# A change to a kernel

A Trainium2 kernel in Tile. Each change is traced through the code before it is run; then its result is given, and at the end why.

## The inputs

From the reference program:

~~~python
D_MODEL = 1024
BATCH = 1
SEQ = 512
DEPTH = 1
DEC_BATCH = 1
DEC_SEQ = 2048
PAST_LEN = 128
HEAD_DIM = 64
DIFF_HEADS = D_MODEL // (4 * HEAD_DIM)
DIFF_VDIM = 2 * HEAD_DIM
DIFF_WIDTH = DIFF_HEADS * DIFF_VDIM
SWA_HEADS = D_MODEL // (2 * HEAD_DIM)
SWA_KV_HEADS = SWA_HEADS // 4
SWA_GROUP = SWA_HEADS // SWA_KV_HEADS
SWA_WIDTH = SWA_HEADS * HEAD_DIM
MIX_WIDTH = DIFF_WIDTH + SWA_WIDTH
WINDOW = 128
BLOCK = 128
QBLOCK = 128
N_EXPERTS = 16
EXPERT_FF = 1024
CAPACITY_FACTOR = 2
ROPE_THETA = 10000.0
EPS = 1e-6
W_DQ = DIFF_HEADS * 2 * HEAD_DIM
W_DK = DIFF_HEADS * 2 * HEAD_DIM
W_DV = DIFF_WIDTH
W_SQ = SWA_HEADS * HEAD_DIM
W_SK = SWA_KV_HEADS * HEAD_DIM
W_SV = SWA_KV_HEADS * HEAD_DIM
IN_WIDTH = W_DQ + W_DK + W_DV + W_SQ + W_SK + W_SV
kernel_name = "hymba_diff_band_gqa_expert_choice_encoder"
_drawn_inputs = setup_inputs
def setup_inputs(seed: int = 0) -> dict:
    key = jax.random.key(seed)
    ks = jax.random.split(key, 24)
    f32 = jnp.float32
    nrm = lambda k, shape, s: jax.random.normal(k, shape, f32) * s
    gain = lambda k, shape: 1.0 + 0.05 * jax.random.normal(k, shape, f32)
    return {
        "x_prompt": nrm(ks[0], (BATCH, SEQ, D_MODEL), 1.0),
        "x_sample": nrm(ks[1], (DEC_BATCH, DEC_SEQ, D_MODEL), 1.0),
        "attn_norm": gain(ks[2], (DEPTH, D_MODEL)),
        "w_in": nrm(ks[3], (DEPTH, D_MODEL, IN_WIDTH), D_MODEL ** -0.5),
        "diff_q_norm": gain(ks[4], (DEPTH, HEAD_DIM)),
        "diff_k_norm": gain(ks[5], (DEPTH, HEAD_DIM)),
        "lambda_q1": nrm(ks[6], (DEPTH, HEAD_DIM), 0.1),
        "lambda_k1": nrm(ks[7], (DEPTH, HEAD_DIM), 0.1),
        "lambda_q2": nrm(ks[8], (DEPTH, HEAD_DIM), 0.1),
        "lambda_k2": nrm(ks[9], (DEPTH, HEAD_DIM), 0.1),
        "diff_subln": gain(ks[10], (DEPTH, DIFF_VDIM)),
        "swa_q_norm": gain(ks[11], (DEPTH, HEAD_DIM)),
        "swa_k_norm": gain(ks[12], (DEPTH, HEAD_DIM)),
        "swa_sink": nrm(ks[13], (DEPTH, SWA_HEADS), 0.5),
        "w_out": nrm(ks[14], (DEPTH, MIX_WIDTH, D_MODEL), MIX_WIDTH ** -0.5),
        "ffn_norm": gain(ks[15], (DEPTH, D_MODEL)),
        "w_router": nrm(ks[16], (DEPTH, D_MODEL, N_EXPERTS), D_MODEL ** -0.5),
        "w_gate": nrm(ks[17], (DEPTH, N_EXPERTS, D_MODEL, EXPERT_FF), D_MODEL ** -0.5),
        "w_up": nrm(ks[18], (DEPTH, N_EXPERTS, D_MODEL, EXPERT_FF), D_MODEL ** -0.5),
        "w_down": nrm(ks[19], (DEPTH, N_EXPERTS, EXPERT_FF, D_MODEL), EXPERT_FF ** -0.5),
    }
def setup_inputs(seed=0):
    import zlib
    import numpy as np
    out = dict(_drawn_inputs(seed))
    spreads = {}
    factors = {'lambda_q1': 87.24,
     'lambda_k2': 100.924,
     'swa_q_norm': 6.672,
     'swa_k_norm': 8.0,
     'swa_sink': 8.0,
     'lambda_k1': 3.313}
    for name, (base, spread) in spreads.items():
        noise = np.random.default_rng([zlib.crc32(name.encode()), seed]).standard_normal(out[name].shape)
        drawn = base * np.exp(spread * noise) if base else spread * noise
        out[name] = __import__('jax').numpy.asarray(drawn.astype(out[name].dtype))
    for name, factor in factors.items():
        out[name] = (out[name] * factor).astype(out[name].dtype)
    return out
~~~

## The kernel

This version passes the check below. Parts that the changes do not touch are left out, as marked.

~~~python
import math
from contextlib import ExitStack
import concourse.bass as bass
import concourse.tile as tile
from concourse import mybir
from concourse.masks import make_identity
F32 = mybir.dt.float32
F32R = mybir.dt.float32r
BF = mybir.dt.bfloat16
I32 = mybir.dt.int32
AF = mybir.ActivationFunctionType
OP = mybir.AluOpType
AX = mybir.AxisListType.X
PSUM = bass.MemoryType.PSUM
DRAM = bass.MemoryType.DRAM
P = 128
D = 1024
KD = D // P
HD = 64
NS, NP = 16, 4
NB = NS + NP
T = NB * P
HEADS = 4
# ... lines 24 to 27 left out
SCALE = 1.0 / math.sqrt(HD)
# ... lines 29 to 31 left out
class Plan:
    def __init__(s):
        s.ops, s.last, s.readers, s.rings = [], {}, {}, {}
    def listed(s, ring):
        return [] if ring is None else ring if isinstance(ring, list) else [ring]
    def place(s, ring):
        for name, n, key in s.listed(ring):
            s.rings.setdefault(name, []).append((key, []))
    def op(s, turn, engine, length, f, *args, r=(), w=(), ring=None):
        i = len(s.ops)
        deps = {s.last[k] for k in [*r, *w] if k in s.last}
        for k in w:
            deps |= s.readers.pop(k, set())
            s.last[k] = i
        for name, n, key in s.listed(ring):
            keys = s.rings.setdefault(name, [])
            if keys:
                deps |= set(keys[-1][1][:1])
            if len(keys) >= n:
                deps |= set(keys[-n][1])
            keys.append((key, []))
        for k in r:
            s.readers.setdefault(k, set()).add(i)
        for keys in s.rings.values():
            for key, users in keys:
                if key in r or key in w:
                    users.append(i)
        s.ops.append((engine, length, f, args, deps - {i}, turn))
        return i
    def run(s):
        n = len(s.ops)
        after = [[] for _ in range(n)]
        left = [len(o[4]) for o in s.ops]
        for i, o in enumerate(s.ops):
            for d in o[4]:
                after[d].append(i)
        free, wait, ready = {}, {}, [0.0] * n
        for i in range(n):
            if not left[i]:
                wait.setdefault(s.ops[i][0], []).append(i)
        order = []
        for _ in range(n):
            best = None
            for e, c in wait.items():
                if c:
                    t = max(free.get(e, 0.0), min(ready[i] for i in c))
                    turn, i = min((s.ops[i][5], i) for i in c if ready[i] <= t)
                    if best is None or (t, turn, i) < best[:3]:
                        best = t, turn, i, e
            t, _, i, e = best
            wait[e].remove(i)
            order.append((t, i))
            end = free[e] = t + s.ops[i][1]
            for j in after[i]:
                lat = 0.0 if s.ops[j][0] == e else 0.2 if e == "pe" else 0.1
                ready[j] = max(ready[j], end + lat)
                left[j] -= 1
                if not left[j]:
                    wait.setdefault(s.ops[j][0], []).append(j)
        for t, i in sorted(order):
            s.ops[i][2](*s.ops[i][3])
def hybrid_encoder_kernel(tc, a, out_s, out_p):
    nc = tc.nc
    ctx = ExitStack()
    def pool(stack, name, bufs=1, space=None, side=None):
        if space is DRAM:
            return stack.enter_context(tc.tile_pool(name=name, bufs=bufs, space=space))
        kw = {} if space is None else {"space": space}
        if side is not None:
            kw["side"] = side
        return stack.enter_context(tc.tile_pool(name=name, bufs=bufs, reuse_waits="tile", **kw))
    with ctx:
# ... lines 104 to 107 left out
        q_d = dram.tile([HEADS, 2, P, T], F32, name="q_d")
        k_d = dram.tile([HEADS, 2, P, T], F32, name="k_d")
# ... lines 110 to 114 left out
        rstd_all = keep.tile([P, NB], F32, name="rstd_all")
        epsx_all = keep.tile([P, NB], F32, name="epsx_all")
        attn_g = cst.tile([P, KD], F32, name="attn_g")
        ident = cst.tile([P, P], F32, name="ident")
# ... lines 119 to 121 left out
        subln8 = cst.tile([P, 2 * HD], F32, name="subln8")
# ... lines 123 to 133 left out
        def split_w(hi, lo, raw, gain=None):
            if gain is None:
                nc.scalar.activation(hi, raw, AF.Copy)
                nc.vector.tensor_sub(lo, raw, hi.bitcast(F32))
            else:
                nc.scalar.activation(hi, raw, AF.Copy, scale=gain)
                nc.vector.scalar_tensor_tensor(lo, raw, gain, hi.bitcast(F32), op0=OP.mult, op1=OP.subtract)
        def mm3(out, xh, xl, wh, wl, start, stop):
            nc.tensor.matmul(out, xh, wh, start=start, stop=False)
            nc.tensor.matmul(out, xh, wl, start=False, stop=False)
            nc.tensor.matmul(out, xl, wh, start=False, stop=stop)
        def posblk(b):
# ... lines 146 to 153 stand in the diff
            wk = pool(st, "wkA", 2)
            first = ExitStack()
            wr = pool(first, "wrA", 2, side="right")
            xtp = pool(first, "xtA", 3, side="right")
            ps = pool(st, "psA", 2, PSUM)
            ps1 = pool(st, "psA1", 1, PSUM)
            def load_xr(b):
                xr = xrp.tile([P, KD, P], F32, name="xr")
                nc.sync.dma_start(xr, a["xT"][b])
                return xr
            def x_tiles(p=None):
                return [(p or xsp).tile([P, KD, P], F32R, name=f"x{c}", bufs=1 if p else 2) for c in "hl"]
            def split_x(xr, eng=nc.vector, p=None):
                xh, xl = x_tiles(p)
                nc.scalar.activation(xh, xr, AF.Copy)
# ... lines 169 to 187 left out
            def load_cs():
                cs = []
                for i in range(2):
                    t = xtp.tile([P, NS, HD], F32, name="cs", tag="xtok")
                    nc.sync.dma_start(t, a["cos_sin"][:, i])
                    cs.append(t)
                return cs
            def load_g(name):
                return bcast_row(wk.tile([P, HD], F32, name="grow"), a[name], HD)
            def rope_table(cs, g, i, eng=nc.vector):
                gc = one.tile([P, NS, HD], F32, name=f"gc{i}")
                gs = one.tile([P, NS, HD], F32, name=f"gs{i}")
                eng.tensor_mul(gc, cs[0], g[:, None, :].to_broadcast([P, NS, HD]))
# ... lines 201 to 203 left out
            def squares(z, n):
                sq = wk.tile([P, 512], F32, name="sq")
                nc.scalar.activation(sq[:, :n], z, AF.Square)
                return sq
            def rope_1(z, G, tab, b, sq_first=True, eng=nc.gpsimd):
                n = G * HD
                if sq_first:
                    sq = squares(z, n)
                gc, gs = tab
                pb = posblk(b)
                t1 = (wk.tile([P, 512], F32, name="t1") if G == 8 else smp.tile([P, P], F32, name="t1k", bufs=2))
                t2 = wk.tile([P, 512], F32, name="t2")
                nc.vector.tensor_tensor(t1[:, :n].rearrange("p (g d) -> p g d", d=HD),
                                        z.rearrange("p (g d) -> p g d", d=HD),
                                        gc[:, pb, None, :].to_broadcast([P, G, HD]), op=OP.mult)
# ... lines 219 to 223 left out
                if not sq_first:
                    sq = squares(z, n)
                return t1, sq, G, b
            def rope_2(r):
                t1, sq, G, b = r
                n = G * HD
                ss = wk.tile([P, 8], F32, name="ss")
                nc.vector.tensor_reduce(ss[:, :G], sq[:, :n].rearrange("p (g d) -> p g d", d=HD), axis=AX, op=OP.add)
                nc.vector.tensor_scalar(ss[:, :G], ss[:, :G], 1.0 / HD, epsx_all[:, b:b + 1], op0=OP.mult, op1=OP.add)
# ... lines 233 to 237 left out
            def rope_b(r, eng=nc.vector):
                t1, f, G = r
                v = t1[:, :G * HD].rearrange("p (g d) -> p g d", d=HD)
                eng.tensor_tensor(v, v, f[:, :G, None].to_broadcast([P, G, HD]), op=OP.mult)
            def split_pairs(pk, q, n):
                for h in range(n):
                    nc.tensor.transpose(pk[:, h, :], q[:, h * P:(h + 1) * P], ident)
                hl = wk.tile([P, HEADS, 2, P], F32R, name="hl")
                nc.scalar.activation(hl[:, :n, 0, :], pk[:, :n], AF.Copy)
                nc.vector.tensor_sub(hl[:, :n, 1, :], pk[:, :n], hl[:, :n, 0, :].bitcast(F32))
                return hl
            def store_pairs(dst, q, b):
                pk = ps1.tile([P, HEADS, P], F32, name="pk", tag="pk")
                hl = split_pairs(pk, q, HEADS)
                nc.sync.dma_start(dst[:, :, :, b * P:(b + 1) * P].rearrange("h s p t -> p (h s) t"),
                                  hl.rearrange("p h s t -> p (h s) t").bitcast(F32))
            def zt(tag="z"):
                return ps.tile([P, 512], F32, name=tag, tag=tag)
            def mm_k(z, xhl, w, k, n=512):
                mm3(z, xhl[0][:, k, :], xhl[1][:, k, :], w[0][k][:, :n], w[1][k][:, :n], k == 0, k == KD - 1)
            def proj(z, xhl, w, n=512, at=None):
                for k in range(KD):
                    mm_k(z, xhl, w, k, n)
                    if at is not None:
                        at(k)
# ... lines 263 to 269 left out
            raws.append(load_w(a["w_in"][0], 1, True))
            xr[2] = load_xr(2)
            nc.vector.memset(nhalf, -0.5)
            make_identity(nc, ident)
# ... lines 274 to 279 left out
            Z, R, X = {}, {}, {}
            W = [new_w(wp0, "w0")]
            X[0] = split_x(xr[0])
            for k in range(KD):
                split_k(W[0], raws[k // 4][:, k % 4, :], k)
                if k == 1:
                    X[1] = split_x(xr[1])
            for b in range(2):
                Z[b, 0] = zt()
            for k in range(KD):
                for b in range(2):
                    mm_k(Z[b, 0], X[b], W[0], k)
# ... lines 292 to 294 left out
            raws.append(load_w(a["w_in"][1], 1, True))
            xt = load_xtok(0)
            xr[3] = load_xr(3)
            X[2] = split_x(xr[2], nc.gpsimd, xtp)
            W.append(new_w(wp1, "w1"))
            Z[2, 0] = zt("bt")
            proj(Z[2, 0], X[2], W[0])
            def rope_now(b, c):
                R[b, c] = rope_1(Z[b, c], 8, tabs[c], b, True, nc.vector)
            def norm_now(b, c):
                R[b, c] = rope_2(R[b, c])
                rope_b(R[b, c])
# ... lines 307 to 316 left out
            tabs.append(rope_table(cs, gs[1], 1))
            rope_b(R[0, 0])
            for b in range(2):
                Z[b, 1] = zt()
            for k in range(KD):
                for b in range(2):
                    mm_k(Z[b, 1], X[b], W[1], k)
# ... lines 324 to 335 left out
            X[3] = split_x(xr[3])
            xr[4] = load_xr(4)
            R[0, 1] = rope_2(R[0, 1])
            Z[2, 1] = zt("bt")
            def at_2(k):
                if k == 2:
                    store_pairs(q_d, R[2, 0][0], 2)
                    rope_b(R[0, 1])
# ... lines 344 to 346 left out
            proj(Z[2, 1], X[2], W[1], 512, at_2)
# ... lines 348 to 352 left out
            wv = new_w(wpv, "wv")
            def consts_1():
# ... lines 355 to 360 left out
                bcast_row(subln8, a["diff_subln"], 2 * HD)
                lam = one.tile([P, 4, HD], F32, name="lam", tag="misc")
                for i, n in enumerate(("q1", "k1", "q2", "k2")):
                    bcast_row(lam[:, i], a["lambda_" + n], HD)
# ... lines 365 to 375 left out
            RING = 4
            SQ, SV, SM, RK, RQ, M8, PS, PT, PO, BO = ({} for _ in range(10))
            for b in range(3, NB):
                end = b == NB - 1
                def at_q(k):
                    if b in (4, 5) and k % 2:
                        split_k(wv, raws[b - 4][:, k // 2, :], 4 * (b - 4) + k // 2)
# ... lines 383 to 387 left out
                    if k == 5:
                        rope_b(R[b - 1, 1])
                def at_k(k):
                    if k == 2:
                        store_pairs(k_d, R[b - 1, 1][0], b - 1)
                    if k == 6:
                        rope_b(R[b, 0])
                if b == 3:
                    raws = [load_w(a["w_in"][2], h, True) for h in range(2)]
                Z[b, 0] = zt()
                proj(Z[b, 0], X[b], W[0], 512, at_q)
                R[b, 0] = rope_a(Z[b, 0], 8, tabs[0], b)
                nxt = (b + 1) % NB
                X[nxt] = split_x(xr[nxt])
                if end:
                    wq = new_w(wp0, "w0")
# ... lines 404 to 410 left out
                if b + 2 < NB:
                    xt = load_xtok(b + 2)
                Z[b, 1] = zt()
                proj(Z[b, 1], X[b], W[1], 512, at_k)
                R[b, 1] = rope_a(Z[b, 1], 8, tabs[1], b)
                xr[(b + 2) % NB] = load_xr((b + 2) % NB)
                if b == NB - 3:
                    raws = [load_w(a["w_in"][3], h) for h in range(2)]
                if b == NB - 2:
                    cs = load_cs()
                    g_q, g_k = load_g("swa_q_norm"), load_g("swa_k_norm")
                if b == 8:
                    lam = consts_1()
                if b == 10:
                    consts_2(lam)
            w1 = wp1.tile([P, 2 * KD * 512], F32R, name="w1")
            t = w1[:, :2 * KD * 256].rearrange("p (s k n) -> p s k n", s=2, k=KD)
            wkv = [[t[:, s, k] for k in range(KD)] for s in range(2)]
# ... lines 429 to 436 stand in the diff
            proj(z0, X[0], wv, 512, lambda k: store_pairs(q_d, R[NB - 1, 0][0], NB - 1) if k == 7 else None)
            for k in range(KD):
                split_k(wkv, kv_raw[:, k, :], k)
            rope_b(R[NB - 1, 1])
            tab_k = rope_table(cs, g_k, 1)
            values(0, z0)
            first.close()
            smp = pool(st, "smA", 1, side="right")
            ptp = pool(st, "ptA", 2, side="right")
            mask3 = smp.tile([P, 3 * P], F32, name="mask3")
            nc.vector.memset(mask3[:, P:2 * P], 0.0)
            nc.vector.tensor_scalar(mask3[:, 0:P], jp_i, 0.0, NEG, op0=OP.is_lt, op1=OP.mult)
            nc.vector.tensor_scalar(mask3[:, 2 * P:], jp_i, 0.0, NEG, op0=OP.is_gt, op1=OP.mult)
            def store_k(b):
                t1, f, G = RK[b]
                kd = smp.tile([P, 2, 2, HD], F32, name="kd", bufs=2)
                nc.vector.tensor_tensor(kd, t1.rearrange("p (g d) -> p g d", d=HD)[:, :, None].to_broadcast([P, 2, 2, HD]),
# ... lines 454 to 469 stand in the diff
            def store_qi(b, i):
                half = [slice(r * HD, (r + 1) * HD) for r in range(2)]
                if i == 0:
                    pk = PS[b] = ps1.tile([P, HEADS, P], F32, name="pk", tag="pk")
                    for p in range(HEADS):
                        nc.tensor.transpose(pk[:, p, :], RQ[b][0][:, p * P:(p + 1) * P], ident)
                elif i == 1:
                    SQ[b] = sq2 if b % 2 else smp.tile([P, HEADS, 2, P], F32R, name="sqs", bufs=1)
                    for r in range(2):
                        nc.scalar.activation(SQ[b][half[r], :, r], PS[b][half[r]], AF.Copy)
                else:
                    qs, pk = SQ[b], PS.pop(b)
                    for r in range(2):
                        nc.vector.tensor_sub(qs[half[1 - r], :, r], pk[half[r]], qs[half[r], :, r].bitcast(F32))
                    SQ[b] = qs.rearrange("p h r t -> p (h r) t")
            def window(b):
                first, last = (0, NS - 1) if b < NS else (NS, NB - 1)
                lo_b, hi_b = max(b - 1, first), min(b + 1, last)
                return lo_b, hi_b - lo_b + 1
            def band_s(b, h):
                lo_b, nk = window(b)
                keys = slice(lo_b % RING * P, (lo_b % RING + nk) * P)
                w = nk * P
                g = h // 4
                s = PS[b, h] = ps.tile([P, 3 * P], F32, name="bs")
                nc.tensor.matmul(s[:, :w], SQ[b][:, h, :], skT[:, g, 0, keys], start=True, stop=False)
                nc.tensor.matmul(s[:, :w], SQ[b][:, h, :], skT[:, g, 1, keys], start=False, stop=True)
            def band_m(b, h):
# ... lines 498 to 500 left out
                if h == 0:
                    M8[b] = wk.tile([P, 5, 8], F32, name="m8")
                s = PS.pop((b, h))
                sm = SM[b, h] = smp.tile([P, 3 * P], F32, name="sm", bufs=7)
                nc.vector.tensor_tensor_reduce(sm[:, :w], s[:, :w], mask3[:, m0:m0 + w], scale=1.0,
                                               scalar=NEG, op0=OP.add, op1=OP.max, accum_out=M8[b][:, 4, h:h + 1])
            def band_p(b, c):
                m8 = M8[b]
                hs = slice(2 * c, 2 * c + 2)
                nc.vector.scalar_tensor_tensor(m8[:, 0, hs], m8[:, 4, hs], -SCALE, nsink[:, hs], op0=OP.mult, op1=OP.min)
                nc.vector.tensor_sub(m8[:, 1, hs], m8[:, 0, hs], nsink[:, hs])
            def band_e(b, h):
                w = window(b)[1] * P
                m8 = M8[b]
                sm = SM[b, h]
                nc.scalar.activation(sm[:, :w], sm[:, :w], AF.Exp, bias=m8[:, 0, h:h + 1], scale=SCALE,
                                     accum_out=m8[:, 2, h:h + 1])
                if h % 2:
                    nc.scalar.activation(m8[:, 1, h - 1:h + 1], m8[:, 1, h - 1:h + 1], AF.Exp)
            def band_n(b, c):
                m8 = M8[b]
                hs = slice(2 * c, 2 * c + 2)
                nc.vector.tensor_add(m8[:, 2, hs], m8[:, 2, hs], m8[:, 1, hs])
                nc.vector.reciprocal(m8[:, 3, hs], m8[:, 2, hs])
# ... lines 525 to 528 left out
            def band_t(b, h):
                nk = window(b)[1]
                p = PS[b, h] = ps.tile([P, 3, P], F32, name="bt")
                sm = SM.pop((b, h))
                for j in range(nk):
                    nc.tensor.transpose(p[:, j, :], sm[:, j * P:(j + 1) * P], ident)
            def band_h(b, h):
# ... lines 536 to 539 left out
                nc.scalar.activation(PT[b, c][:, 0, :nk, i], PS[b, h][:, :nk], AF.Copy)
            def band_l(b, h):
# ... lines 542 to 544 left out
                nc.vector.tensor_sub(pt[:, 1, :nk, i], PS.pop((b, h))[:, :nk], pt[:, 0, :nk, i].bitcast(F32))
            def band_v(b, c):
                lo_b, nk = window(b)
                g = c // 2
                pt = PT.pop((b, c))
                if c % 2 == 0:
                    PO[b, g] = ps1.tile([P, 2, 2, P], F32, name="po", tag="po")
# ... lines 552 to 555 left out
                                         start=(n == 0), stop=(n == 2 * nk - 1))
                        n += 1
            def band_o(b, g, i):
                po = PO[b, g].rearrange("p c i t -> p (c i) t")
                if i == 0:
                    o = BO[b, g] = wk.tile([P, 4, P], F32, name="bo", tag="vv" if b < NB - 1 else "t2")
                    nc.scalar.activation(o[:HD], po[HD:], AF.Copy)
                elif i == 1:
                    o = BO[b, g]
                    nc.vector.tensor_add(o[:HD], o[:HD], po[:HD])
                else:
                    nc.gpsimd.dma_start(so_d[g * 4 * HD:(g + 1) * 4 * HD, b * P:(b + 1) * P].rearrange("(i d) t -> d i t", d=HD),
# ... lines 568 to 574 stand in the diff
            def kv_post2(b, r1, v, zv):
                nc.vector.scalar_tensor_tensor(v[:, :, 1], zv, rstd_all[:, b:b + 1], v[:, :, 0].bitcast(F32),
                                               op0=OP.mult, op1=OP.subtract)
                SV[b] = v.rearrange("p g s d -> p g (s d)")
# ... lines 579 to 584 stand in the diff
                k = slice(2 * i, 2 * i + 2)
                xh, xl = X[b]
                nc.scalar.activation(xh[:, k], xr[b][:, k], AF.Copy)
                nc.gpsimd.tensor_sub(xl[:, k], xr[b][:, k], xh[:, k].bitcast(F32))
            events = []
            clock = [0]
            def at(dt, f, *args):
                events.append((clock[0] + dt, len(events), f, args))
            def tick(dt):
                clock[0] += dt
                while True:
                    due = [e for e in events if e[2] is not None and e[0] <= clock[0]]
                    if not due:
                        return
                    e = min(due, key=lambda e: e[:2])
                    events[e[1]] = (e[0], e[1], None, None)
                    e[2](*e[3])
            def part_k(b):
                zk = zt()
                proj(zk[:, :256], X[b], wkv, 256, lambda k: tick(1))
                kv = kv_post(b, zk)
                at(3, kv_post2, b, *kv)
                at(14, store_k, b)
                at(22, store_k2, b)
            def part_q(b):
                z = zt()
# ... lines 611 to 622 stand in the diff
                pm = [(b, i, "m") for i in (h - 1, h)]
                m8 = (b, "m8", c)
                ops = [(1, "pe", 0.32, [("q", b)], [s], ("bs", 2, s), band_s, h),
                       (1, "dve", 0.47, [s], [m], [("sm", 7, m)] + ([("m8", 2, (b, "m8"))] if h == 0 else []), band_m, h)]
                if odd:
                    ops += [(1, "dve", 0.15, pm, [m8], None, band_p, c),
                            (3, "act", 0.5, [m8], pm[:1], None, band_e, h - 1),
                            (7, "act", 0.6, [m8], pm[1:], None, band_e, h),
                            (11, "dve", 0.15, pm, [m8], None, band_n, c),
                            (11, "pool", 0.55, [m8], pm[:1], None, band_d, h - 1),
                            (11, "pool", 0.55, [m8], pm[1:], None, band_d, h)]
                ops += [(30, "pe", 0.33, [m], [t], ("bt", 2, t), band_t, h),
                        (30, "act", 0.45, [t], [pt], None if odd else ("pt", 2, pt), band_h, h),
                        (30, "dve", 0.47, [t], [pt], None, band_l, h)]
                if odd:
                    ops.append((38, "pe", 0.66, [pt], [po], ("po", 1, po) if c % 2 == 0 else None, band_v, c))
                if h % 4 == 3:
# ... lines 640 to 660 stand in the diff
            store_pairs(k_d, R[NB - 1, 1][0], NB - 1)
            for i in range(4):
                next_x(1, i)
            part_k(0)
            xr[2] = load_xr(2)
            for b in range(1, NB):
                if b + 2 < NB:
                    xr[b + 2] = load_xr(b + 2)
                if b + 1 < NB:
# ... lines 670 to 679 stand in the diff
        kp1 = pool(stay, "kC1")
        kp0 = pool(stay, "kC0")
        mxp = pool(stay, "mxD", 2)
        with ExitStack() as st:
            qp = pool(st, "qC", 2)
            pp = pool(st, "pC", 2)
            vp = pool(st, "vC", 2)
            wk = pool(st, "wkC", 6)
            pss = pool(st, "psC", 3, PSUM)
# ... lines 689 to 696 stand in the diff
                load_k(k, k_d[h, :, :, :NS * P].rearrange("s (c d) t -> d c s t", d=HD))
                keys[h] = k
            def load_values(h):
                v = vp.tile([P, NS, P], F32, name="vd")
                nc.sync.dma_start(v, v_d[:NS * P, h * P:(h + 1) * P].rearrange("(b p) d -> p b d", p=P))
                values[h] = v
            def load_queries(h, i):
                q = queries[h, i] = qp.tile([P, 2, 4 * P], F32R, name="qd")
                for s in range(2):
                    nc.sync.dma_start(q[s * HD:(s + 1) * HD].bitcast(F32),
                                      q_d[h, s, :, 4 * i * P:4 * (i + 1) * P].rearrange("(c d) t -> d c t", d=HD))
            def load_prompt(h):
                t = pp.tile([P, 6, NP * P], F32R, name="ph")
                k = t[:, :4].rearrange("p (c s) n -> p c s n", c=2)
                load_k(k, k_d[h, :, :, NS * P:].rearrange("s (c d) t -> d c s t", d=HD))
                for s in range(2):
                    nc.sync.dma_start(t[s * HD:(s + 1) * HD, 4:].bitcast(F32),
                                      q_d[h, s, :, NS * P:].rearrange("(c d) t -> d c t", d=HD))
# ... lines 715 to 718 left out
            class Unit:
# ... lines 720 to 725 left out
                def values(u, kb):
                    return values[u.h][:, kb, :]
# ... lines 728 to 744 left out
                def exp(u, j):
# ... lines 746 to 751 left out
                    nc.scalar.activation(u.pr[c][:, half * 1024:(half + 1) * 1024], u.S.pop(j), AF.Exp,
# ... lines 753 to 770 left out
                def t(u, g):
                    u.pt = ps1.tile([P, 4, P], F32, name="cpt")
                    for j in range(4):
                        kb = 4 * g + j
                        nc.tensor.transpose(u.pt[:, j, :], u.pr[0][:, kb * P:(kb + 1) * P], ident)
                def tc(u, g):
                    if g == 0:
                        u.aT = pp.tile([P, u.nb, P], F32, name="aT", bufs=2)
                    nc.scalar.activation(u.aT[:, 4 * g:4 * g + 4, :], u.pt, AF.Copy)
                def pv(u, g):
                    if g == 0:
                        u.po = ps1.tile([P, 512], F32, name="cpo")[:, :P]
                    for j in range(4):
                        kb = 4 * g + j
                        nc.tensor.matmul(u.po, u.aT[:, kb, :], u.values(kb), start=(kb == 0), stop=(kb == u.nb - 1))
                def fin(u, i):
# ... lines 787 to 789 left out
                    elif i == 1:
# ... lines 791 to 793 left out
                    elif i == 2:
                        nc.vector.tensor_scalar(u.ss[:, 1:2], u.ss[:, 0:1], 1.0 / P, EPS, op0=OP.mult, op1=OP.add)
                    elif i == 3:
# ... lines 797 to 802 left out
                def plan(u, pl):
                    k, q = ("k", u.h), ("q", u.h, u.i // 4)
                    op = lambda kind, *a, **kw: pl.op(u.n + TURN[kind], *a, **kw)
                    s, m, p, r = ([(u, x, j) for j in range(4)] for x in "smpr")
                    for c in range(2):
                        for j in range(2 * c, 2 * c + 2):
                            op(f"q{j}", "pe", 0.87, u.q, j, r=[k, q], w=[s[j]], ring=("s", 3, s[j]))
                            op(f"m{j}", "dve", 1.15 + 0.25 * (j % 2), u.m, j, r=[s[j]] + m[:j], w=[m[j]])
                        for j in range(2 * c, 2 * c + 2):
                            op(f"e{j}", "act", 1.1, u.exp, j, r=[s[j], m[2 * c], m[2 * c + 1]] + p[:j], w=[p[j]],
                               ring=None if j % 2 else (f"p{c}", 3 - c, p[j]))
# ... lines 814 to 818 left out
                def plan_out(u, op, v, p):
                    t, a, o, f = (u, "t"), (u, "a"), (u, "o"), (u, "f")
                    for g in range(u.nb // 4):
                        op(f"t{g}", "pe", 0.44, u.t, g, r=p[:1] if g == 0 else p[:2], w=[t], ring=("t", 1, t))
                        op(f"a{g}", "act", 0.5, u.tc, g, r=[t], w=[(a, g)], ring=None if g else ("a", 2, (a, g)))
                        op(f"o{g}", "pe", 0.87, u.pv, g, r=[(a, g), (a, 0), v], w=[o], ring=None if g else ("o", 1, o))
                    for i, (e, d) in enumerate((("dve", 0.27), ("act", 0.3), ("dve", 0.13), ("pool", 0.5), ("dve", 0.27))):
                        op("f", e, d, u.fin, i, r=[o] if i == 0 else [], w=[f])
                    late = u.h == HEADS - 1 and u.i >= u.nb - 4
                    op("f", "pool" if late else "sp", 1.1 if late else 0.1, u.store, late, r=[f], w=[("st", u.n)])
            class Prompt(Unit):
# ... lines 830 to 840 left out
                def values(u, kb):
                    return prompts[u.h][2][:, kb, :]
# ... lines 843 to 848 left out
                def start(u):
                    u.q()
                    u.m()
                    at(2, u.exp)
                    at(3, u.ratio)
                    for i in range(2):
                        at(3, u.combine_p, i)
                    at(11, u.t, 0)
                    at(11, u.tc, 0)
                    at(12, u.pv, 0)
                    for i, dt in enumerate((12, 12, 14, 14, 16)):
                        at(dt, u.fin, i)
                    at(16, u.store, False)
# ... lines 862 to 867 left out
            def split_wo_h(c, h, k):
                if h == k == 0:
                    new_wo(c)
                nc.scalar.activation(wo[c][:, 0, 4 * h + k], wo_raw[c, h][:, k * 512:(k + 1) * 512], AF.Copy)
# ... lines 872 to 874 left out
            def load_mx(b):
                tok = slice(b * P, (b + 1) * P)
                mix = mxp.tile([P, 512], F32, name="mix")
                nc.sync.dma_start(mix, do_d[tok, :])
                mixT = mxp.tile([P, 4, P], F32, name="mixT")
                nc.sync.dma_start(mixT, so_d[:, tok].rearrange("(k p) t -> p k t", p=P))
# ... lines 881 to 890 left out
            def first_t():
                MT[0] = mt_tiles()
                first["t"] = ps1.tile([P, 4, P], F32, name="cpt")
                for k in range(4):
                    nc.tensor.transpose(first["t"][:, k, :], MX[0][0][:, k * P:(k + 1) * P], ident)
            def first_split(i):
                src = first["t"] if i < 2 else MX[0][1]
                hi, lo = (t[:, i // 2 * 4:i // 2 * 4 + 4] for t in MT[0])
                if i % 2 == 0:
                    nc.scalar.activation(hi, src, AF.Copy)
# ... lines 901 to 908 left out
            H, N2, NT_, MT, MX, RT, first = ({} for _ in range(7))
            wo, wo_raw = {}, {}
            TURN = dict(a0=-0.01, a1=-0.49, a2=0.61, a3=0.45, c=-1.42, e0=2.6, e1=2.66, e2=-0.18, e3=-0.49, f=-0.45, m0=0.03, m1=-3.4, m2=3.71, m3=1.29, o0=3.18, o1=1.34, o2=7.13, o3=1.53, q0=0.59, q1=1.65, q2=1.38, q3=-2.66, r=-0.28, t0=2.07, t1=-1.63, t2=1.25, t3=0.21, v=0.48)
            pl = Plan()
            def plan_queries(h, i):
                pl.op(-1, "load", 2, load_queries, h, i, w=[("q", h, i)], ring=("qd", 2, ("q", h, i)))
            def plan_keys(h):
                pl.op(-1, "load", 20, load_keys, h, w=[("k", h)], ring=(f"kd{h % 2}", 1, ("k", h)))
            def plan_values(h):
                pl.op(-1, "load", 5, load_values, h, w=[("v", h)], ring=("vd", 2, ("v", h)))
            stream = [(h, i) for h in range(HEADS) for i in range(NS // 4)]
            plan_queries(*stream.pop(0))
            plan_keys(0)
            plan_values(0)
            plan_queries(*stream.pop(0))
            plan_keys(1)
            late = NS * (HEADS - 1)
            for h in range(HEADS):
                for i in range(NS):
                    if h * NS + i == late + NS - 3:
                        pl.op(-1, "load", 2, first_mx, w=["mx"], r=[("st", late + j) for j in range(4)])
                        pl.op(late + NS - 4, "pe", 0.44, first_t, r=["mx"], w=["mt"], ring=("t", 1, "mt"))
                        for j, (e, d) in enumerate((("act", 0.5), ("dve", 0.6), ("act", 0.6), ("pool", 1.25))):
                            pl.op(late + NS - 4, e, d, first_split, j, r=["mx", "mt"] + [("ms", j - 1)] * (j % 2), w=[("ms", j)])
                    Unit(h * NS + i, h, i).plan(pl)
                    if i % 4 == 3 and stream:
                        plan_queries(*stream.pop(0))
                    if i == 3 and h + 1 < HEADS:
# ... lines 937 to 939 left out
            for c in range(2):
                for h in range(2):
                    raw = ("wr", c, h)
                    pl.op(-1, "load", 3, load_wo, c, h, w=[raw], ring=("wr", 2, raw))
                    for k in range(0 if c else 4):
                        hi, n = ("wh", h, k), late + 4 + 4 * h + k
                        pl.op(n, "act", 0.6, split_wo_h, c, h, k, r=[raw, ("wh", 0, 0)], w=[hi], ring=None if h + k else ("kd0", 1, hi))
                        pl.op(n, "pool", 1.25, split_wo_l, c, h, k, nc.gpsimd, r=[raw, hi], w=[("wl", h, k)])
            for k in range(KD):
                pl.op(late + NS + 8, "pe", 0.64, first_out, k, r=[("wl", 1, 3), ("ms", 3 if k > 3 else 1)], w=["out"],
                      ring=None if k else ("s", 3, "out"))
            pl.op(late + NS + 8, "dve", 0.6, first_add, r=["out", "mx"])
            pl.run()
        affs = keep.tile([P, NS, E], F32, name="affs")
        affp = keep.tile([P, NP, E], F32, name="affp")
        slots = keep.tile([P, NS, E], F32, name="slots")
# ... lines 956 to 962 left out
        def choose(aff, slot, nb, C, nm):
# ... lines 964 to 975 left out
            for i in range(30 // bits):
# ... lines 977 to 994 left out
                with nc.allow_low_precision(reason="sums of at most seven equal powers of two are exact"):
# ... lines 996 to 1002 left out
            with nc.allow_low_precision(reason="sums of at most sixteen ones are exact"):
# ... lines 1004 to 1040 left out
        def w_load():
            if loaded[0] < len(chunks):
                key, src = chunks[loaded[0]]
                raw = wrw.tile([P, 2048], F32, name="wraw")
                nc.sync.dma_start(raw, src)
                raws.append((key, raw))
                loaded[0] += 1
        def w_split(part=None):
            if raws:
                key, raw = raws[0]
                if not part:
                    split[key] = [wsp.tile([P, 2048], F32R, name=f"w{c}") for c in ("hi", "lo")]
                hi, lo = split[key]
                if part is None:
                    split_w(hi, lo, raw)
                else:
                    cs = slice(part * 512, (part + 1) * 512)
                    nc.scalar.activation(hi[:, cs], raw[:, cs], AF.Copy)
                    nc.gpsimd.tensor_sub(lo[:, cs], raw[:, cs], hi[:, cs].bitcast(F32))
                if part is None or part == 3:
                    raws.pop(0)
# ... lines 1062 to 1105 left out
        X = []
        for e in range(E):
            x = Exp()
            x.e = e
            X.append(x)
# ... lines 1111 to 1118 left out
        with ExitStack() as st:
            wp = pool(st, "wD")
            wk = pool(st, "wkD", 2)
            ps = pss = ps1 = pool(st, "psD", 1, PSUM)
# ... lines 1123 to 1129 left out
            def split_m(mx):
                hi, lo = mt_tiles()
                pt = ps.tile([P, 4, P], F32, name="cpt")
                for k in range(4):
                    nc.tensor.transpose(pt[:, k, :], mx[0][:, k * P:(k + 1) * P], ident)
                split_w(hi[:, :4], lo[:, :4], pt)
                nc.scalar.activation(hi[:, 4:], mx[1], AF.Copy)
                nc.gpsimd.tensor_sub(lo[:, 4:], mx[1], hi[:, 4:].bitcast(F32))
                return hi, lo
            def slow(b):
                return NS <= b < NB - 1
            def split_n(b):
                src = N2[b]
                pt = ps.tile([P, KD, P], F32, name="dpt")
                for k in range(KD):
                    nc.tensor.transpose(pt[:, k, :], src[:, k * P:(k + 1) * P], ident)
# ... lines 1146 to 1160 left out
            def norm2(b):
# ... lines 1162 to 1169 left out
                if slow(b):
                    nc.scalar.activation(n2, h, AF.Copy, scale=s[:, 2:3])
# ... lines 1172 to 1176 left out
            def router(b, pr=None):
                nh, nl = NT_[b]
                pr = small_ps() if pr is None else pr
                for j, n in enumerate((nh, nl)):
# ... lines 1181 to 1184 left out
                nc.scalar.activation(lt, pr[:2 * E, :P], AF.Copy)
                RT[b] = pr, lt
            def router_2(b):
                out, n2d, r, aff = where(b)
                pr, lt = RT.pop(b)
                nc.tensor.transpose(pr[:, P:P + 2 * E], lt, ident[:2 * E, :2 * E])
# ... lines 1191 to 1208 left out
            def slot():
                if gens:
                    try:
                        next(gens[0])
                    except StopIteration:
                        gens.pop(0)
# ... lines 1215 to 1274 left out
        with ExitStack() as st:
# ... lines 1276 to 1299 left out
            def turn(x, k):
# ... lines 1301 to 1522 left out
~~~

## The check

Each version is built for the chip and then run in the instruction-level simulator with its race detector on. The run must end, and the outputs must be finite and agree with the reference within bounds. A version can fail by a data race, a semaphore race, a deadlock, NaN or inf, wrong values, a read of memory that it has not written, or a refusal by the build. The simulator fills memory that was never written with NaN and refuses most reads of bytes that still belong to an earlier tile. Tile gives a tile its slot at its first write; tiles of one tag take their slots in the order in which the code first writes them, while other ready work may be reordered; a deadlock over slots is found when the kernel is built.

## Change 1, to the kernel above

~~~diff
--- before.py
+++ after.py
@@ -146,8 +146,8 @@
             return b if b < NS else b - NS
         with ExitStack() as st:
             wp1 = pool(st, "wA1")
+            wp0 = pool(st, "wA0")
             wpv = pool(st, "wAv")
-            wp0 = pool(st, "wA0")
             xrp = pool(st, "xrA", 2)
             xsp = pool(st, "xsA", 2)
             one = pool(st, "oneA", 1)
@@ -429,8 +429,8 @@
             n = 4 * (RING + 2) * P
             skT = w1[:, 2 * KD * 256:2 * KD * 256 + n].rearrange("p (g s t) -> p g s t", g=2, s=2)
             sq2 = w1[:, 2 * KD * 256 + n:].rearrange("p (h r t) -> p h r t", h=HEADS, r=2)
-            def values(b, z):
-                v = wk.tile([P, 512], F32, name="vv", tag="vv")
+            def values(b, z, tag="vv"):
+                v = wk.tile([P, 512], F32, name="vv", tag=tag)
                 nc.scalar.activation(v, z, AF.Copy, scale=rstd_all[:, b:b + 1])
                 nc.sync.dma_start(v_d[b * P:(b + 1) * P, :], v)
             z0 = zt("bt")
@@ -454,16 +454,22 @@
                                         f[:, :G, None, None].to_broadcast([P, 2, 2, HD]), op=OP.mult)
                 RK[b] = kd
             def store_k2(b):
-                pk = ps1.tile([P, HEADS, P], F32, name="pk", tag="pk")
-                for g in range(2):
-                    nc.tensor.transpose(pk[:, g, :], RK[b][:, g].rearrange("p r d -> p (r d)"), ident)
+                for i in range(3):
+                    store_ki(b, i)
+            def store_ki(b, i):
                 sl = b % RING
                 tok = slice(sl * P, (sl + 1) * P)
-                nc.scalar.activation(skT[:, :, 0, tok], pk[:, :2], AF.Copy)
-                nc.vector.tensor_sub(skT[:, :, 1, tok], pk[:, :2], skT[:, :, 0, tok].bitcast(F32))
-                if sl < 2:
-                    nc.sync.dma_start(skT[:, :, :, (sl + RING) * P:(sl + RING + 1) * P].bitcast(F32),
-                                      skT[:, :, :, tok].bitcast(F32))
+                if i == 0:
+                    pk = PS[b, "k"] = ps1.tile([P, HEADS, P], F32, name="pk", tag="pk")
+                    for g in range(2):
+                        nc.tensor.transpose(pk[:, g, :], RK[b][:, g].rearrange("p r d -> p (r d)"), ident)
+                elif i == 1:
+                    nc.scalar.activation(skT[:, :, 0, tok], PS[b, "k"][:, :2], AF.Copy)
+                else:
+                    nc.vector.tensor_sub(skT[:, :, 1, tok], PS.pop((b, "k"))[:, :2], skT[:, :, 0, tok].bitcast(F32))
+                    if sl < 2:
+                        nc.sync.dma_start(skT[:, :, :, (sl + RING) * P:(sl + RING + 1) * P].bitcast(F32),
+                                          skT[:, :, :, tok].bitcast(F32))
             def store_q(b):
                 for i in range(3):
                     store_qi(b, i)
@@ -568,7 +574,7 @@
                                         BO[b, g][:HD])
             def kv_post(b, z):
                 r1 = rope_1(z[:, :128], 2, tab_k, b, False)
-                v = smp.tile([P, 2, 2, HD], F32R, name="sv", bufs=5)
+                v = smp.tile([P, 2, 2, HD], F32R, name="sv", bufs=6)
                 zv = z[:, 128:256].rearrange("p (g d) -> p g d", g=2)
                 nc.scalar.activation(v[:, :, 0], zv, AF.Copy, scale=rstd_all[:, b:b + 1])
                 return r1, v, zv
@@ -579,6 +585,8 @@
                 RK[b] = rope_2(r1)
             def rope_q(b, r1):
                 RQ[b] = rope_2(r1)
+            def rope_q2(b):
+                rope_b(RQ[b], nc.gpsimd)
             def next_x(b, i):
                 if i == 0:
                     X[b] = x_tiles()
@@ -611,12 +619,19 @@
                 proj(z, X[b], wq, 512, lambda k: tick(2))
                 r1 = rope_1(z, 8, tab_q, b, False)
                 at(10, rope_q, b, r1)
-                at(14, lambda: rope_b(RQ[b], nc.gpsimd))
+                at(14, rope_q2, b)
                 at(34, store_q, b)
             def part_v(b):
                 z = zt()
                 proj(z, X[b], wv, 512, lambda k: tick(2))
                 values(b, z)
+            def late_v(b, k):
+                if k == 0:
+                    PS[b, "v"] = zt()
+                if k < KD:
+                    mm_k(PS[b, "v"], X[b], wv, k)
+                else:
+                    values(b, PS.pop((b, "v")), "sq")
             def band_ops(b, h):
                 c, g, odd = h // 2, h // 4, h % 2
                 s, m, t, pt, po, o = (b, h, "s"), (b, h, "m"), (b, h, "t"), (b, c, "pt"), (b, g, "po"), (b, g, "o")
@@ -640,21 +655,42 @@
                     ops += [(40, e, d, [po], [o], r, band_o, g, i) for i, (e, d, r) in enumerate(
                         (("act", 0.55, ("vv" if b < NB - 1 else "t2", 2, o)), ("dve", 0.6, None), ("pool", 1.1, None)))]
                 return ops
-            def band(b):
+            def band(b, dt0):
                 for h in range(8):
                     for dt, _, _, _, _, _, f, *args in band_ops(b, h):
-                        at(5 * h + dt, f, b, *args)
+                        at(dt0 + 5 * h + dt, f, b, *args)
             def drain():
-                left = {(f, args) for _, _, f, args in events if f is not None}
-                ops = [(40 * b + 5 * h + op[0], b, h, op) for b in range(NB - 3, NB) for h in range(8) for op in band_ops(b, h)]
+                left = {(f, args[:1] if f is rope_q else args) for _, _, f, args in events if f is not None}
+                y, z = NB - 2, NB - 1
+                others = {(store_q, (y,)), (store_q, (z,)), (store_k2, (z,)), (rope_q, (z,)), (rope_q2, (z,))}
+                ops = [(40 * b + 5 * h + op[0], b, h, op) for b in range(NB - 4, NB) for h in range(8) for op in band_ops(b, h)]
+                known = {(op[3][6], (op[1], *op[3][7:])) for op in ops}
+                assert left - known == others, left - known
+                turn = {f: args for _, _, f, args in events if f is rope_q}
                 pl = Plan()
-                for i, (e, d) in enumerate((("pe", 0.45), ("act", 1.0), ("dve", 1.1))):
-                    pl.op(0, e, d, store_qi, NB - 1, i, w=[("q", NB - 1)])
-                for _, b, h, (_, e, d, r, w, ring, f, *args) in sorted(ops, key=lambda op: op[0]):
-                    if b > NB - 3 or (f, (b, *args)) in left:
-                        pl.op(8 * b + h, e, d, f, b, *args, r=[*r, (b, "m8")], w=w, ring=ring)
-                    else:
+                todo = [(40 * b - 22 + 0.1 * i, -1, [e, d, [("rq", b)], [("q", b)],
+                         (("pk", 1, (b, "pk")) if i == 0 else (f"sq{b % 2}", 1, ("q", b)) if i == 1 else None), store_qi, b, i])
+                        for b in (y, z) for i, (e, d) in enumerate((("pe", 0.45), ("act", 1.0), ("dve", 1.1)))]
+                todo += [(40 * z - 50 + 0.1 * i, -1, [e, d, [], [("k", z)], ("pk", 1, (z, "pk2")) if i == 0 else None, store_ki, z, i])
+                         for i, (e, d) in enumerate((("pe", 0.25), ("act", 0.6), ("dve", 0.6)))]
+                todo += [(40 * z - 46, -1, ["dve", 0.9, [], [("rq", z)], None, rope_q, *turn[rope_q]]),
+                         (40 * z - 45, -1, ["pool", 1.6, [], [("rq", z)], None, rope_q2, z])]
+                for b in (y, z):
+                    for k in range(KD + 1):
+                        todo.append((40 * z, 1000 + k, ["act" if k == KD else "pe", 0.69, [("rq", z)] if k == KD else [], [("lv", b)], None, late_v, b, k]))
+                for t, b, h, (_, e, d, r, w, ring, f, *args) in ops:
+                    r = [*r, (b, "m8")] + ([("k", z)] if f is band_s and b >= y else [])
+                    skip = b < y and (f, (b, *args)) not in left
+                    todo.append((t, 8 * b + h, [e, d, r, w, ring, None if skip else f, b, *args]))
+                for b in (NB - 4, NB - 3):
+                    pl.place((f"sq{b % 2}", 1, ("q", b)))
+                for _, n, (e, d, r, w, ring, f, *args) in sorted(todo, key=lambda op: op[0]):
+                    if f is None:
                         pl.place(ring)
+                        continue
+                    if f in (store_qi, store_ki):
+                        r = [*r, (args[0], "pk" if f is store_qi else "pk2")]
+                    pl.op(n, e, d, f, *args, r=r, w=w, ring=ring)
                 pl.run()
                 events.clear()
             part_q(0)
@@ -670,10 +706,11 @@
                     for i in range(4):
                         at(4 + 8 * i, next_x, b + 1, i)
                 if b >= 2:
-                    band(b - 2)
+                    band(b - 2, 16 if b == NB - 1 else 0)
                 part_k(b)
                 part_q(b)
-                part_v(b)
+                if b < NB - 2:
+                    part_v(b)
             drain()
         wrw = pool(ctx, "wrE", 2, side="right")
         stay = ExitStack()
@@ -689,8 +726,8 @@
             ps1 = pool(st, "psC1", 1, PSUM)
             keys, values, queries, prompts = {}, {}, {}, {}
             def load_k(t, src):
-                for r in range(2):
-                    for c in range(2):
+                for c in range(2):
+                    for r in range(2):
                         nc.sync.dma_start(t[r * HD:(r + 1) * HD, c].bitcast(F32), src[:, c])
             def load_keys(h):
                 k = (kp1 if h % 2 else kp0).tile([P, 2, 2, NS * P], F32R, name="kd")
~~~

### Trace

1. The diff, hunk by hunk.
 - `wp0` is entered before `wpv`, so those two SBUF pools swap places.
 - `values` gains `tag="vv"`.
 - `store_k2` becomes three `store_ki` steps through `PS[b, "k"]` (PSUM tag `pk`).
 - `sv` goes from 5 to 6 buffers, in `smp`.
 - `rope_q2` is named instead of a lambda.
 - `late_v` is new: PSUM tag `z`, SBUF tag `sq`, reading `X[b]` and `wv`.
 - `band` takes `dt0`. `drain` is rebuilt over blocks 16 to 19.
 - The main loop drops `part_v` for b = 18 and 19 and gives `band(17, 16)`.
 - `load_k` swaps its two loops.

2. Pool order and `load_k`. Does anything depend on `wA0` or `wAv` sitting at a place? Tiles are reached by handle only, and later pools are opened with `reuse_waits="tile"`. In `load_k` the four (r, c) pairs are the same and write disjoint slices `t[r*HD:(r+1)*HD, c]`. Only issue order changes, and no DMA reads another's bytes.

3. Clock. `part_q(0)` gives 16 and `part_k(0)` gives 24, so block b starts at 40b-16. Block 18 starts at 704. Without `part_v` it takes 8+16 = 24, so block 19 starts at 728 and ends at 752. `band(16)` is based at 704. `band(17)` is based at 728+16 = 744, which is 40·17+64, the usual phase.

4. Is `X[19]` complete when `part_k(19)` reads it? `next_x(19, i)` was due at 704+4+8i, which is 708, 716, 724 and 732. The last one falls inside `part_k(19)`. `proj` calls `tick(1)` after each k, so after k=3 the clock is 732 and i=3 writes k 6 and 7. `mm_k` reads k=6 only after that. The margin is two trips, and the writes precede the reads in program order.

5. `sv` ring. `kv_post(19)` takes a slot at 736. Band 15 reads blocks 14 and 15, and its last `band_v` is due at 664+35+38 = 737. With five slots, block 19 would take block 14's slot before that read. With six it takes block 13's, whose last reader is `band_v` of block 14, at 697. The growth is 2·2·64·4 = 1024 bytes. The total cannot be formed from the printed lines.

6. Other rings under the shortened blocks.
 - `z`: zk19 takes zk18's slot (last read at 715). The q19 tile takes q18's slot, whose readers were issued in `part_q(18)`.
 - `sq`: k18 at 712, q18 at 728 (read by `rope_q` at 738), k19 at 736, q19 at 752. q19 takes q18's after its read.
 - `t1`: q19 at 752 takes q17's, last read by `store_q(17)` at 722. q18's stays live for the drain.
 - The factor f, allocated in left-out lines of `rope_2`: with two slots, k19 at 739 takes k18's (used by 726), while q18's is used at 742.
 None of these waits on a later reader.

7. The assertion `left - known == others`. Left at 752: `store_q(18)` at 762, `store_k2(19)` at 736+22 = 758, `rope_q(19)` at 762, `rope_q2(19)` at 766, `store_q(19)` at 786. Gone by then: `store_k(19)` at 750, `kv_post2(19)` at 739, `rope_q2(18)` at 742, and the last of band 15 at 739. Bands 16 and 17 are in `known`, because `range(NB - 4, NB)` starts at 16. `rope_q` args are cut to `(19,)`. The sets are equal.

8. The `todo` lists unpack as `(e, d, r, w, ring, f, *args)`. For `store_qi` the args are b, i; for `late_v` b, k; for `rope_q` `*turn[rope_q]` gives (19, r1). Skipped bands carry `None` and only place their ring. Dependencies always point to ops recorded earlier, so the Plan has no cycle. Every length is positive, so sorting by (t, i) keeps producers first.

9. Are the drain's values written before use? Sorted times: `store_qi(18)` 698, `store_ki(19)` 710, `rope_q(19)` 714, `rope_q2(19)` 715, band 18 from 721, `store_qi(19)` 738. `store_qi(19)` reads `("rq", 19)`, last written by `rope_q2`. `band_s` of 18 and 19 reads `("k", 19)`, recorded at 710, and `("q", b)`.

10. `pk` has one slot: (18,"pk"), then (19,"pk2"), then (19,"pk"). Each op's r gains its own key, so all three steps are users and the next owner waits on them through `keys[-n][1]`. `PS[b]`, `PS[b, "k"]`, `PS[b, "v"]` and `PS[b, h]` are distinct keys.

11. Query buffers. Block 18 uses `sqs` with one slot. `band_s(16, 7)` was due at 704+36 = 740, already issued. Block 19 uses `sq2`, still read by `band_s(17, h)` up to sorted time 680+36 = 716. These become users of the placed `("q", 17)` before 738, and `store_qi(19, 1)` waits on them. Without the placement the new queries could be issued over the old ones; the loop `for b in (NB - 4, NB - 3)` closes it.

12. Key ring. Block 19 goes to slot 3, over block 15. Readers of 15 are bands 14 and 15, both issued. Band 17's window is 16 to 18, slots 0 to 2. Band 18 starts at slot 1 and covers 1 to 3. Band 19 covers 2 and 3. Since sl=3, no mirror copy is due.

13. `m8` ring: (16), (17) placed, (18) at 721 waits on users of (16), the last at 640+35+40 = 715. `po`: `band_v(16, 0)` at 683 is skipped and placed, then `band_v(16, 1)` at 693 joins as its user. Both lists are in sorted order, hence full.

14. `late_v`. `X[18]` and `X[19]` hold both `xsp` slots, since no block 20 is split. `wv` is never rewritten. Two `z` banks serve two accumulations; earlier readers of those banks were issued before the drain. Key `("lv", b)` chains k=0..8, with start at k=0 and stop at k=7. Each group has its own bank, so no other `first_mm` clears its bits, in line with the Trainium skill's PSUM page. ScalarE reads PSUM and writes fp32 SBUF, which is legal.

15. Could `values` take `sq` while `rope_q(19)` still has to read it? The first late tile takes k19's slot, the second q19's. The k=KD step reads `("rq", 19)`, so both come after `rope_q`. The output tile is [P, 512] F32, the shape of `sq`. Its DMA reader is issued in the same call, so no slot hangs. The name `values` is rebound to a dict only after `drain()`.

16. Weighing. The riskiest new access is the `sq` slot reused by `late_v` against `rope_q(19)`, closed by `[("rq", z)] if k == KD`. Next is `sq2`, closed by `pl.place`, and `X[19]` at 732, closed by the tick order. What remains open is 1 KiB more in `smp`, whose total is not visible. The forecast is that the version passes.

Verdict before the run: it passes the check (chance of passing: 88 in 100).

### Result

The version passed the check. It also gave the right result on a Trainium2 chip.

## Why change 1 passed

A near version deadlocked:

~~~text
DeadlockException: Deadlock detected!
Tile sm_7740 (needed by I-7741, InstCustomDveAnt from kernel.py::511) is waiting for a slot of tag 'sm' (without tag= or offset=, a tile's tag is its name) of pool 'smA' (bufs=7); all of that tag's slots are held by sm_7564, sm_7598, sm_7610, sm_7643, sm_7653, sm_7698, sm_7713.
If the tiles on a line above must be live at the same time, raise bufs= for their tag or give some of them another tag.
  line 1555, in kernel: with tile.TileContext(nc) as tc:
~~~

From that version to this one:

~~~diff
--- before.py
+++ after.py
@@ -575,5 +575,5 @@
             def kv_post(b, z):
                 r1 = rope_1(z[:, :128], 2, tab_k, b, False)
-                v = smp.tile([P, 2, 2, HD], F32R, name="sv", bufs=5)
+                v = smp.tile([P, 2, 2, HD], F32R, name="sv", bufs=6)
                 zv = z[:, 128:256].rearrange("p (g d) -> p g d", g=2)
                 nc.scalar.activation(v[:, :, 0], zv, AF.Copy, scale=rstd_all[:, b:b + 1])
@@ -656,8 +656,8 @@
                         (("act", 0.55, ("vv" if b < NB - 1 else "t2", 2, o)), ("dve", 0.6, None), ("pool", 1.1, None)))]
                 return ops
-            def band(b):
+            def band(b, dt0):
                 for h in range(8):
                     for dt, _, _, _, _, _, f, *args in band_ops(b, h):
-                        at(5 * h + dt, f, b, *args)
+                        at(dt0 + 5 * h + dt, f, b, *args)
             def drain():
                 left = {(f, args[:1] if f is rope_q else args) for _, _, f, args in events if f is not None}
@@ -707,5 +707,5 @@
                         at(4 + 8 * i, next_x, b + 1, i)
                 if b >= 2:
-                    band(b - 2)
+                    band(b - 2, 16 if b == NB - 1 else 0)
                 part_k(b)
                 part_q(b)
~~~

The easiest place to break it was the `sm` ring in the shortened tail. `part_v` is gone for blocks 18 and 19, so block 18 runs 704 to 728 and block 19 starts at 728. The code's `at` offsets and `bufs=7` give the counts.

With `band(b - 2, 16 if b == NB - 1 else 0)`, band 17 is based at 744, 40 after band 16. Each `sm` is written at 5h+1 and last read by `band_t` at 5h+30, so six are live at a time.

The near version bases band 17 at 728. `sm` writes then interleave: (17,0) at 729, (16,5) at 730, (17,1) at 734, (16,6) at 735. Already at 735, in code order, eight are live.

The message says the seven slots of `sm` are all held when `sm_7740` needs one. The spacing of its ids likely makes the holders (16,4) to (16,7) and (17,0) to (17,2), and the waiter (17,3). Why `band_t(16,4)` could not go first is not named.

The near version also had `sv` at `bufs=5`: block 19's `sv`, due at 736, would need block 14's slot, read until 737. Six slots avoid that. Neither edit was run alone. The deciding rule, from the message, is that a tile waits while all slots of its tag are held.

The trace in hindsight. Step 3 comes nearest: it derives band 17 at 744, "the usual phase". Step 5 correctly finds the `sv` collision, 736 against 737. The trace never counts the `sm` ring, the one the near version's message names, so its reasons close only part of the real risk. The result settles step 5's open space sum: the added 1024 bytes fit. Step 6 rested on left-out lines of `rope_2` for the factor f; the pass agrees with it.

To carry over. When a software-pipelined loop body is shortened for its last trips, recount the live tiles of each ring whose events keep fixed offsets, across both overlapping blocks, against its `bufs`.
